# A change to a kernel

A Trainium2 kernel in Tile. Each change is traced through the code before it is run; then its result is given, and at the end why.

## The inputs

From the reference program:

~~~python
D_MODEL = 1024
BATCH = 1
SEQ = 256
DEPTH = 2
N_HYB = (DEPTH + 1) // 2
N_REC = DEPTH // 2
NORM_EPS = 1e-6
CONV_K = 4
D_FF = 2816
D_SSM = D_MODEL
SSM_HEAD_DIM = 64
SSM_HEADS = D_SSM // SSM_HEAD_DIM
SSM_GROUPS = 2
SSM_STATE = 128
SSM_CONV_DIM = D_SSM + 2 * SSM_GROUPS * SSM_STATE
SSD_CHUNK = 128
FOX_HEAD_DIM = 128
FOX_HEADS = 8
D_FOX = FOX_HEADS * FOX_HEAD_DIM
Q_BLOCK = 128
HYB_IN = D_SSM + SSM_CONV_DIM + SSM_HEADS + 3 * D_FOX + FOX_HEADS
D_RNN = D_MODEL
RNN_BLOCKS = 8
RNN_BLOCK = D_RNN // RNN_BLOCKS
RG_LRU_C = 8.0
kernel_name = "hybrid_ssd_fox_rglru_macaron_sandwich"
~~~

The reference program's inputs, by name, type and shape:

~~~text
x: float32 [1, 256, 1024]
norm_g: float32 [2, 6, 1024]
ffn_w_in: float32 [2, 2, 1024, 5632]
ffn_w_out: float32 [2, 2, 2816, 1024]
hyb_w_in: float32 [1, 1024, 5656]
ssm_conv_w: float32 [1, 4, 1536]
ssm_conv_b: float32 [1, 1536]
ssm_dt_bias: float32 [1, 16]
ssm_a_log: float32 [1, 16]
ssm_d: float32 [1, 16]
ssm_norm_g: float32 [1, 1024]
fox_b_f: float32 [1, 8]
hyb_w_out: float32 [1, 2048, 1024]
rec_w_in: float32 [1, 1024, 2048]
rec_conv_w: float32 [1, 4, 1024]
rec_conv_b: float32 [1, 1024]
rec_w_a: float32 [1, 8, 128, 128]
rec_b_a: float32 [1, 1024]
rec_w_x: float32 [1, 8, 128, 128]
rec_b_x: float32 [1, 1024]
rec_lambda: float32 [1, 1024]
rec_w_out: float32 [1, 1024, 1024]
~~~

## The kernel

This version passes the check below. Parts that the changes do not touch are left out, as marked.

~~~python
from contextlib import ExitStack
import concourse.bass as bass
import concourse.tile as tile
from concourse import mybir
from concourse.masks import make_causal_mask, make_identity, make_upper_triangular
from concourse._compat import with_exitstack
F32 = mybir.dt.float32
F32R = mybir.dt.float32r
BF16 = mybir.dt.bfloat16
AF = mybir.ActivationFunctionType
ALU = mybir.AluOpType
AX = mybir.AxisListType
PSUM = bass.MemoryType.PSUM
P = 128
NT = 2
DM = 1024
KT = DM // P
# ... lines 18 to 20 left out
FOX = 8
EPS = 1e-6
NEG = -1e30
SLAB = 1024
NA = 3
# ... lines 26 to 32 stand in the diff
    def out(f):
        plan.append(("O", ph, f, 0))
        if f < NF - DEFER:
            plan.append(("O", ph, f, 1))
        else:
            late.append(f)
    for f in range(NA, NF):
        plan.append(("B", ph, f))
        for _ in range(2 if len(pend) > 1 else 1):
            out(pend.pop(0))
        pend.append(f)
    plan.append(("O", ph, late.pop(0), 1))
    plan += [("O", ph, NF - 1, 0), ("END", ph, 0)]
    return plan + [("O", ph, f, 1) for f in late + [NF - 1]] + [("END", ph, 1)]
def out_plan(ph, n, defer):
    plan = []
    for k in range(n):
        plan.append(("O", ph, k, 0))
        if k < n - defer:
            plan.append(("O", ph, k, 1))
    plan.append(("END", ph, 0))
    return plan + [("O", ph, k, 1) for k in range(n - defer, n)] + [("END", ph, 1)]
# ... lines 55 to 62 stand in the diff
        plan += [("Q", ph, h), ("K", ph, h)]
    return plan + out_plan(ph, 16, DEFER - 1)
def rec_plan(ph):
    plan = [("RA", ph, c, t) for cs in ((0, 1, 2), (3,)) for t in range(NT) for c in cs]
    plan += [("GATE", ph, n) for n in range(8)]
    return plan + out_plan(ph, 8, DEFER - 1)
def slabs_of(op):
# ... lines 70 to 85 stand in the diff
    wp = ctx.enter_context(tc.tile_pool(name="wp", bufs=1))
    work = ctx.enter_context(tc.tile_pool(name="work", bufs=1))
# ... lines 88 to 94 stand in the diff
            n *= size
        clock[0] += n * (1 if rhs.dtype == F32R and n >= 256 else 4) / 2400.0
        pe.matmul(ps, lhsT=lhsT, rhs=rhs, start=start, stop=stop)
    def flip(ps, src):
# ... lines 99 to 106 stand in the diff
        item = [clock[0], gen]
        later.append(item)
        step(item)
    def catch_up():
        while later:
            item = min(later, key=lambda i: i[0])
            if item[0] > clock[0]:
                break
# ... lines 115 to 121 stand in the diff
        return psa.tile([P, 512], F32, name="side")
    xs = []
    for t in range(NT):
        xt = res.tile([P, DM], F32, name=f"x{t}")
        sp.dma_start(xt, x_in[t * P:(t + 1) * P, :])
        xs.append(xt)
    ident = const.tile([P, P], F32, name="ident")
    make_identity(nc, ident)
    plans = []
    for ph, what in enumerate(PHASES):
        plans.append({"ffn": ffn_plan, "hyb": hyb_plan, "rec": rec_plan}[what[0]](ph))
    order, where = [], {}
    for plan in plans:
        for op in plan:
            for key in slabs_of(op):
                if key not in where:
                    where[key] = len(order)
                    order.append(key)
    def slab_src(key):
        kind, ph = key[0], key[1]
        what = PHASES[ph]
        if kind == "I":
            return ffn_in[what[1], what[2], key[2], key[3]]
        if kind == "O":
            if what[0] == "ffn":
                return ffn_out[what[1], what[2], key[2]]
            return (hyb_out if what[0] == "hyb" else rec_out)[key[2]]
        if kind == "V":
            return hyb_v[key[2], key[3]]
        if kind == "RA":
# ... lines 152 to 169 stand in the diff
            late = is_late(key)
            if late and key[1] not in pools:
                break
# ... lines 173 to 195 stand in the diff
        dve.tensor_tensor(dst, ps[:, 0:256], tmp, op=ALU.add)
    def mm_wide(ps, steps):
        n = len(steps)
        for k, (sh, sl, mhl, mh) in enumerate(steps):
            wide = lambda: mm(ps, sh, mhl, k == 0, k == n - 1)
            if k < n - 1:
                wide()
            mm(ps[:, 0:256], sl, mh, False, False)
            if k == n - 1:
# ... lines 205 to 210 stand in the diff
    dve.memset(powers[:, 0:1], -0.5)
    dve.memset(powers[:, 1:2], 0.5)
    def rstd_of(dst, ms, weight):
        pool.tensor_scalar(dst, ms[:, 0:1], ms[:, 1:2], EPS / weight ** 2, op0=ALU.add, op1=ALU.add)
        pool.tensor_tensor(dst, dst, powers[:, 0:1], op=ALU.pow)
    state = {}
    def g_tile(l, j, name):
# ... lines 218 to 231 stand in the diff
            ms = mean_square([xt[:, 0:512], xt[:, 512:1024]], 1.0)
            r = work.tile([P, 1], F32, name="r", bufs=4)
            rstd_of(r, ms, 1.0)
# ... lines 235 to 243 stand in the diff
                flip(ps[:, k * P:(k + 1) * P], xn[h][:, k * P:(k + 1) * P])
            with tc.high_priority(offset=400):
# ... lines 246 to 251 stand in the diff
    def finish(ph, t, acc, weight):
        xt = xs[t]
# ... lines 254 to 268 stand in the diff
                if last:
                    sp.dma_start(out[t * P:(t + 1) * P, cols], xt[:, cols])
# ... lines 271 to 282 stand in the diff
            wc = slice(h * 512, (h + 1) * 512)
            i = 0
# ... lines 285 to 290 stand in the diff
        mm_wide(ps, [(w_[:, 0, c], w_[:, 1, c], xT[:, k, :, :], xT[:, k, 0, :]) for k, (w_, c) in enumerate(cols)])
        return ps
    def a_tile(xT, t, s):
        ps = rot()
        tt = slice(t * P, (t + 1) * P)
        steps = []
        for k in range(KT):
            c = slice((k % 4) * 256, (k % 4 + 1) * 256)
            w = s[k // 4]
            steps.append((xT[:, k, 0, tt], xT[:, k, 1, tt], w[:, :, c], w[:, 0, c]))
        mm_wide(ps, steps)
        return ps
    def run_ffn(ph, plan, xT, weight, hid):
        n_hid = DEFER + 2
        hidden, accs, made = {}, {}, set()
        def hidden_tile(f):
            if f not in hidden:
                hidden[f] = [hid.tile([P, NT * P], F32R, name="hid", bufs=2 * n_hid) for _ in range(2)]
            return hidden[f]
        def hidden_of(f, t, ps):
            if True:
                sg = hid.tile([P, 256], F32, name="sg", bufs=2)
                halves(sg, ps)
# ... lines 314 to 320 stand in the diff
                cols = slice(t * P, (t + 1) * P)
                split_to(ht[0][:, cols], ht[1][:, cols], pt[:, 0:P])
                made.add((f, t))
        for op in plan:
            kind = op[0]
            s = slabs(op)
            catch_up()
            if kind == "A":
                f, t = op[2], op[3]
                until(lambda: (ph, t) in normed)
                spawn(hidden_of(f, t, a_tile(xT, t, s)))
            elif kind == "B":
                f = op[2]
                pg, pu = (b_tile(xT, None, [(s[k // 4], slice((k % 4) * 256 + off, (k % 4) * 256 + off + P))
                                            for k in range(KT)]) for off in (0, P))
                sg = hid.tile([P, 256], F32, name="sg", bufs=2)
                up = hid.tile([P, 256], F32, name="up", bufs=2)
                halves(sg, pg)
                act.activation(sg, sg, func=AF.Silu)
                halves(up, pu)
                dve.tensor_tensor(up, sg, up, op=ALU.mult)
                ht = hidden_tile(f)
                split_to(ht[0], ht[1], up)
                made.update({(f, 0), (f, 1)})
            elif kind == "O":
                f, t = op[2], op[3]
                until(lambda: (f, t) in made)
                if t not in accs:
                    accs[t] = [side(), side()]
# ... lines 350 to 364 left out
    def softplus(dst, u, n, pool_):
# ... lines 366 to 373 left out
        for c in (15, 13, 11, 9, 7, 5, 3):
            dve.scalar_tensor_tensor(e, e, 1.0 / c, s, op0=ALU.add, op1=ALU.mult)
        dve.scalar_tensor_tensor(e, e, 1.0, z, op0=ALU.add, op1=ALU.mult)
        dve.tensor_scalar(s, u, 0.0, None, op0=ALU.max)
        dve.scalar_tensor_tensor(dst, e, 2.0, s, op0=ALU.mult, op1=ALU.add)
    def conv(src, wts, dst):
        act.activation(dst, src, func=AF.Identity, scale=wts[:, 3:4], bias=wts[:, 4:5])
        for j in (2, 1, 0):
            s = 3 - j
            dve.scalar_tensor_tensor(dst[:, s:256], src[:, 0:256 - s], wts[:, j:j + 1], dst[:, s:256],
                                     op0=ALU.mult, op1=ALU.add)
    def over(ap, n):
        return ap.unsqueeze(2).broadcast_to([P, ap.shape[1], n])
    def each(ap, n):
        return ap.unsqueeze(1).broadcast_to([P, n, ap.shape[1]])
    def run_out(ph, op, n, src, accs, parts, mp, slab):
# ... lines 390 to 395 stand in the diff
        if t not in accs:
            accs[t] = [side(), side()]
        out_step(accs[t], k, t, n, parts[k], slab)
    def run_hyb(ph, plan, xT, mp):
        y = mp.tile([P, 8, 256], F32, name="y")
        o = mp.tile([P, 8, 256], F32, name="o")
        dsk = mp.tile([P, 8], F32, name="dsk")
        act.dma_start(dsk, d_rep)
        gs = mp.tile([P, 8], F32, name="gs")
        act.dma_start(gs, ssm_g)
        cs = mp.tile([P, 64], F32, name="cs")
        dt = mp.tile([P, NT, 24], F32, name="dt")
        dec = mp.tile([P, HEADS], F32, name="dec")
        rows = tc.dram_tile([24, 256], F32, name="rows")
        at_pool = tc.tile_pool(name="at", bufs=1)
        at = at_pool.__enter__()
        v = [at.tile([P, DM], F32, name=f"v{t}") for t in range(NT)]
        sd_pool = tc.tile_pool(name="sd", bufs=1)
        sd = sd_pool.__enter__()
        xc = sd.tile([P, 8, 256], F32, name="xc")
# ... lines 416 to 431 stand in the diff
        csT = sd.tile([24, 256], F32, name="csT")
        cbm = sd.tile([P, 4, P], F32, name="cbm")
        btok = sd.tile([P, 2, P], F32, name="btok")
# ... lines 435 to 441 stand in the diff
            for t in range(NT):
                dve.scalar_tensor_tensor(d[:, t, 0:HEADS], dt[:, t, 0:HEADS], -1.0, am, op0=ALU.mult, op1=ALU.mult)
# ... lines 444 to 450 stand in the diff
            mm(ps[:, 24:48], ones, d0f, False, True)
            mm(ps[:, 48:64], ones, d[:, 0, 0:HEADS], True, True)
            dve.tensor_copy(cs, ps[:, 0:64])
            dve.tensor_tensor(dec, cs[:, 48:64], cs[:, 0:HEADS], op=ALU.subtract)
            act.activation(dec, dec, func=AF.Exp)
            pt = temp()
            mm(pt[0:24, 0:P], d[:, 0, :], upper, True, True)
            mm(pt[0:24, P:256], d[:, 1, :], upper, True, False)
            mm(pt[0:24, P:256], d0f, ones, False, True)
            dve.tensor_copy(csT, pt[0:24, 0:256])
# ... lines 461 to 467 stand in the diff
                    c = slice(t * P, (t + 1) * P)
                    j = 2 * t + g
                    mm(ps[:, j * P:(j + 1) * P], bc[:, g, c], bc[:, 2 + g, c], True, True)
            dve.tensor_tensor(cbm, ps.rearrange("p (j c) -> p j c", j=4), each(upper, 4), op=ALU.mult)
            pb = temp()
            for g in range(2):
                flip(pb[:, g * P:(g + 1) * P], bc[:, g, 0:P])
# ... lines 475 to 483 stand in the diff
                px = temp()
                for j in range(4):
                    flip(px[:, j * P:(j + 1) * P], xc[:, 4 * g + j, t * P:(t + 1) * P])
                X.append(sd.tile([P, 8, 64], F32, name=f"X{t}"))
# ... lines 488 to 494 stand in the diff
            act.copy(st, pst.rearrange("p (h c) -> p h c", h=8))
            for q in range(2):
                h0 = 8 * g + 4 * q
                ca = sd.tile([P, 4, 256], F32, name="ca")
                act.dma_start(ca, rows[h0:h0 + 4, :].rearrange("h t -> (h t)").unsqueeze(0).broadcast_to([P, 4 * 256]))
                gm = []
                for t in range(NT):
                    m = sd.tile([P, 4, P], F32, name="gm", bufs=2)
                    for j in range(4):
                        dve.tensor_scalar(m[:, j, :], ca[:, j, t * P:(t + 1) * P], cs[:, 24 * t + h0 + j:24 * t + h0 + j + 1], 0.0,
                                          op0=ALU.subtract, op1=ALU.min)
                    act.activation(m, m, func=AF.Exp)
                    dve.tensor_tensor(m, m, each(cbm[:, 2 * t + g, :], 4), op=ALU.mult)
                    gm.append(m)
# ... lines 509 to 519 stand in the diff
                        mm(py[r, 0:P], X[0][:, h, :], gm[0][:, j, :], True, True)
                        mm(py[r, P:256], X[1][:, h, :], gm[1][:, j, :], True, False)
                        mm(py[r, P:256], st[:, h, :], ce[:, j, :], False, True)
                    sk = at.tile([P, 256], F32, name="src", bufs=2)
                    dve.scalar_tensor_tensor(sk, xc[:, c, :], dsk[:, c:c + 1], py[:, 0:256], op0=ALU.mult, op1=ALU.add)
                    dve.tensor_tensor(y[:, c, :], y[:, c, :], sk, op=ALU.mult)
            done.add(("scan", g))
            tot = at.tile([P, 256], F32, name="src", bufs=2)
            for j in range(4):
                sq = tot if j == 0 else at.tile([P, 256], F32, name="th", bufs=2)
# ... lines 530 to 536 stand in the diff
            rr = at.tile([P, NT], F32, name="rr", bufs=2)
            dve.tensor_scalar(rr, ps[:, 0:NT], 1.0 / 512.0, 4.0 * EPS, op0=ALU.mult, op1=ALU.add)
            pool.tensor_tensor(rr, rr, powers[:, 0:1].broadcast_to([P, NT]), op=ALU.pow)
            dg = []
# ... lines 541 to 547 stand in the diff
            for j in range(4):
                c = 4 * g + j
                dve.scalar_tensor_tensor(y[:, c, :], y[:, c, :], gs[:, c:c + 1], pr[:, 0:256], op0=ALU.mult, op1=ALU.mult)
                done.add(("out", c))
            done.add(("ssd", g))
            if {("ssd", 0), ("ssd", 1)} <= done:
                sd_pool.__exit__(None, None, None)
        def fox(h):
            qT, kT = qk.pop(("Q", h)), qk.pop(("K", h))
            cumf = at.tile([P, 256], F32, name="cumf", bufs=2)
            act.dma_start(cumf, rows[HEADS + h:HEADS + h + 1, :].broadcast_to([P, 256]))
            m = at.tile([P, 3 * P], F32, name="m", bufs=2)
# ... lines 560 to 566 stand in the diff
            dve.scalar_tensor_tensor(m, ps[:, 0:3 * P], 128.0 ** -0.5, m, op0=ALU.mult, op1=ALU.add)
            mx, sm = at.tile([P, 2], F32, name="mx", bufs=2), at.tile([P, 2], F32, name="sm", bufs=2)
            spans = (slice(0, P), slice(P, 3 * P))
            for t, c in enumerate(spans):
                dve.tensor_reduce(mx[:, t:t + 1], m[:, c], axis=AX.X, op=ALU.max, negate=True)
                act.activation(m[:, c], m[:, c], func=AF.Exp, bias=mx[:, t:t + 1], accum_out=sm[:, t:t + 1])
# ... lines 573 to 585 stand in the diff
            mm(po[:, P:256], v[0][:, hc], pT[:, P:2 * P], True, False)
            mm(po[:, P:256], v[1][:, hc], pT[:, 2 * P:3 * P], False, True)
# ... lines 588 to 594 stand in the diff
        for op in plan:
            kind = op[0]
            s = slabs(op)
            catch_up()
# ... lines 599 to 636 stand in the diff
                k = op[2]
                until(lambda: ("out", k) in done)
                run_out(ph, op, 16, y[:, k, :] if k < 8 else o[:, k - 8, :], accs, parts, mp, s[0])
            else:
                finish(ph, op[2], accs[op[2]], 1.0)
    def run_rec(ph, plan, xT, mp):
        hs = mp.tile([P, 8, 256], F32, name="hs")
        gt = mp.tile([P, 8, 256], F32, name="gt")
# ... lines 645 to 650 left out
        act.dma_start(wx, rec_wx)
        hb = lr.tile([P, 8, 2], F32, name="hb")
        dve.tensor_scalar(hb, rv[:, :, 5:7], 0.5, None, op0=ALU.mult)
        lm, ls = lr.tile([P, 8], F32, name="lm"), lr.tile([P, 8], F32, name="ls")
        dve.tensor_scalar(lm, rv[:, :, 7], -1.0, None, op0=ALU.mult)
        softplus(ls, lm, 8, lr)
        dve.tensor_scalar(ls, ls, -4.0, None, op0=ALU.mult)
        xr = lr.tile([P, 8, 256], F32, name="xr")
# ... lines 659 to 666 stand in the diff
            act.copy(xr[:, 2 * c:2 * c + 2, t * P:(t + 1) * P], pt[:, 0:256].rearrange("p (j c) -> p j c", j=2))
            done.add(("x", c, t))
            if {("x", c, 0), ("x", c, 1)} <= done and c % 2:
                spawn(lru(2 * c - 2))
# ... lines 671 to 677 stand in the diff
            a = lr.tile([P, 4, 256], F32, name="a")
            b = lr.tile([P, 4, 256], F32, name="b")
            for j in range(4):
# ... lines 681 to 688 stand in the diff
                act.activation(i[:, j, :], pi[:, 0:256], func=AF.Tanh, scale=0.5, bias=hb[:, n, 1:2])
                dve.tensor_scalar(r[:, j, :], r[:, j, :], 1.0, ls[:, n:n + 1], op0=ALU.add, op1=ALU.mult)
                dve.scalar_tensor_tensor(i[:, j, :], i[:, j, :], 1.0, c[:, j, :], op0=ALU.add, op1=ALU.mult)
            act.activation(a, r, func=AF.Exp)
            act.activation(r, r, func=AF.Tanh, scale=-1.0)
            act.activation(b, a, func=AF.Square)
            dve.scalar_tensor_tensor(b, b, 1.0, r, op0=ALU.add, op1=ALU.mult)
            act.activation(b, b, func=AF.Sqrt, scale=0.25)
            dve.tensor_tensor(b, b, i, op=ALU.mult)
            for j in range(4):
# ... lines 699 to 710 stand in the diff
        for op in plan:
            kind = op[0]
            s = slabs(op)
            catch_up()
# ... lines 715 to 724 stand in the diff
                until(lambda: ("out", k) in done)
                run_out(ph, op, 8, gt[:, k, :], accs, parts, mp, s[0])
            else:
                finish(ph, op[2], accs[op[2]], 1.0)
    def run(ph, xT):
        what = PHASES[ph]
        l, j = gsrc[ph]
        state["g_post"] = g_tile(l, j + 1, "g_post")
        if ph + 1 < len(PHASES):
            state["g_pre"] = g_tile(gsrc[ph + 1][0], gsrc[ph + 1][1], "g_pre")
        with ExitStack() as mine:
            mp = mine.enter_context(tc.tile_pool(name=f"ph{ph}", bufs=1))
            if what[0] == "ffn":
                pools[ph] = mp
# ... lines 739 to 743 left out
    for ph in range(len(PHASES)):
        xT = run(ph, xT)
_OUT = (256, 1024)
def _arrays(inp):
    import numpy as np
    a = {k: np.asarray(v) for k, v in inp.items()}
    c = np.ascontiguousarray
    L = a["ffn_w_in"].shape[0]
    w = a["ffn_w_in"].reshape(L, 2, 2, 4, P, 2, NF, P)
    ffn_in = c(w.transpose(0, 1, 6, 2, 4, 3, 5, 7)).reshape(L, 2, NF, 2, P, SLAB)
    ffn_out = a["ffn_w_out"].reshape(L, 2, NF, P, DM)
    hw = a["hyb_w_in"][0]
    def cols(m):
        n = m.shape[1] // P
        return c(m.reshape(KT, P, n, P).transpose(2, 1, 0, 3)).reshape(n, P, SLAB)
    def wide(m):
# ... lines 760 to 765 stand in the diff
        "x": a["x"].reshape(256, DM),
# ... lines 767 to 775 stand in the diff
        "d_rep": chan(np.repeat(a["ssm_d"][0], 64)[None], 8)[:, :, 0],
        "ssm_g": chan(a["ssm_norm_g"], 8)[:, :, 0],
        "hyb_out": a["hyb_w_out"][0].reshape(16, P, DM),
        "rec_a": wide(rw[:, 1024:]),
        "rec_cols": cols(rw[:, :1024]),
        "rec_vec": np.concatenate([chan(a["rec_conv_w"][0], 8)] + [chan(a[n], 8) for n in
                                  ("rec_conv_b", "rec_b_a", "rec_b_x", "rec_lambda")], axis=2),
        "rec_wa": a["rec_w_a"][0].transpose(1, 0, 2),
        "rec_wx": a["rec_w_x"][0].transpose(1, 0, 2),
        "rec_out": a["rec_w_out"][0].reshape(8, P, DM),
    }
def kernel(**inputs):
    import numpy as np
# ... lines 789 to 791 left out
    arrays, args = {}, []
    for name, a in _arrays(inputs).items():
        a = np.ascontiguousarray(a)
        arrays[f"in_{name}_dram"] = a
        args.append(nc.dram_tensor(f"in_{name}_dram", a.shape, mybir.dt.from_np(a.dtype), kind="ExternalInput").ap())
    args.append(nc.dram_tensor("out_0_dram", _OUT, F32, kind="ExternalOutput").ap())
# ... lines 798 to 801 left out
~~~

## The check

Each version is built for the chip and then run in the instruction-level simulator with its race detector on. The run must end, and the outputs must be finite and agree with the reference within bounds. A version can fail by a data race, a semaphore race, a deadlock, NaN or inf, wrong values, a read of memory that it has not written, or a refusal by the build. The simulator fills memory that was never written with NaN and refuses most reads of bytes that still belong to an earlier tile. Tile gives a tile its slot at its first write; tiles of one tag take their slots in the order in which the code first writes them, while other ready work may be reordered; a deadlock over slots is found when the kernel is built.

## Change 1, to the kernel above

~~~diff
--- before.py
+++ after.py
@@ -26,7 +26,7 @@
 DEFER = 7
 LATE = 5
 LOOKAHEAD = 6
-LAG_NORM, LAG_HID, LAG_RNN = 6.3, 2.6, 2.6
+MARGIN = 0.4
 def ffn_plan(ph):
     plan = [("A", ph, f, t) for t in range(NT) for f in range(NA)]
     pend, late = list(range(NA)), []
@@ -55,8 +55,8 @@
 def hyb_plan(ph):
     plan = []
     for t in range(NT):
-        plan += [("V", ph, c, t) for c in range(3)] + [("DTF", ph, t)]
-    plan += [("V", ph, 3, t) for t in range(NT)]
+        plan += [("V", ph, c, t) for c in range(3)]
+    plan += [("DTF", ph, 0)] + [("V", ph, 3, t) for t in range(NT)]
     plan += [("XBC", ph, c) for c in (8, 9, 10, 11, 0, 1, 2, 3, 4, 5, 6, 7)]
     plan += [("Z", ph, c) for c in range(8)]
     for h in range(FOX):
@@ -70,16 +70,40 @@
     kind, ph = op[0], op[1]
     if kind in ("A", "B", "V", "RA"):
         return [(kind if kind in ("V", "RA") else "I", ph, op[2], j) for j in range(2)]
-    if kind in ("XBC", "Z", "Q", "K", "GATE", "O"):
+    if kind in ("DTF", "XBC", "Z", "Q", "K", "GATE", "O"):
         return [(kind, ph, op[2])]
     return []
 PHASES = (("ffn", 0, 0), ("hyb", 0), ("ffn", 0, 1), ("ffn", 1, 0), ("rec", 0), ("ffn", 1, 1))
 @with_exitstack
 def hybrid_trunk(ctx: ExitStack, tc: tile.TileContext, x_in, norm_g, ffn_in, ffn_out,
-                 hyb_cols, hyb_v, hyb_dtf, conv_s, bias_dtf, a_log, d_rep, ssm_g, hyb_out,
+                 hyb_cols, hyb_v, conv_s, bias_dtf, a_log, d_rep, ssm_g, hyb_out,
                  rec_a, rec_cols, rec_vec, rec_wa, rec_wx, rec_out, out):
     nc = tc.nc
-    pe, act, dve, pool, sp = nc.tensor, nc.scalar, nc.vector, nc.gpsimd, nc.sync
+    pe, sp = nc.tensor, nc.sync
+    clock, later, ready_at = [0.0], [], [0.0]
+    class Timed:
+        def __init__(self, engine, rates):
+            self.engine, self.rates, self.at = engine, rates, 0.0
+        def __getattr__(self, name):
+            call = getattr(self.engine, name)
+            if name not in self.rates:
+                return call
+            def timed(dst, *args, **kw):
+                n = 1
+                for size in dst.shape[1:]:
+                    n *= size
+                fixed, per = self.rates[name]
+                self.at = max(self.at, clock[0], ready_at[0]) + fixed + per * n
+                if not kw.pop("aside", False):
+                    ready_at[0] = self.at + 0.1
+                return call(dst, *args, **kw)
+            return timed
+    act = Timed(nc.scalar, {"copy": (0.1, 0.00083), "activation": (0.2, 0.00083)})
+    dve = Timed(nc.vector, {"tensor_tensor": (0.07, 0.00104), "scalar_tensor_tensor": (0.13, 0.00104),
+                            "tensor_scalar": (0.13, 0.00052), "tensor_copy": (0.07, 0.00052),
+                            "tensor_reduce": (0.4, 0.0), "tensor_tensor_scan": (0.07, 0.00208), "reciprocal": (0.1, 0.006)})
+    pool = Timed(nc.gpsimd, {"tensor_tensor": (0.2, 0.17), "tensor_scalar": (0.2, 0.001),
+                             "scalar_tensor_tensor": (0.2, 0.002)})
     const = ctx.enter_context(tc.tile_pool(name="const", bufs=1))
     res = ctx.enter_context(tc.tile_pool(name="res", bufs=1))
     rawp = ctx.enter_context(tc.tile_pool(name="rawp", bufs=1))
@@ -88,7 +112,6 @@
     psr = ctx.enter_context(tc.tile_pool(name="psr", bufs=4, space=PSUM))
     psa = ctx.enter_context(tc.tile_pool(name="psa", bufs=4, space=PSUM))
     ctx.enter_context(tc.manual_schedule(engines={mybir.EngineType.PE}))
-    clock, later = [0.0], []
     def mm(ps, lhsT, rhs, start, stop):
         n = 1
         for size in rhs.shape[1:]:
@@ -99,8 +122,10 @@
         clock[0] += 0.11
         pe.transpose(ps, src, ident)
     def step(item):
+        ready_at[0] = clock[0] + 0.2
         try:
-            item[0] = clock[0] + next(item[1])
+            next(item[1])
+            item[0] = ready_at[0] + MARGIN
         except StopIteration:
             later.remove(item)
     def spawn(gen):
@@ -115,7 +140,9 @@
             step(item)
     def until(done):
         while not done():
-            step(min(later, key=lambda i: i[0]))
+            item = min(later, key=lambda i: i[0])
+            clock[0] = max(clock[0], item[0])
+            step(item)
     def rot():
         return psr.tile([P, 512], F32, name="rot")
     def side():
@@ -152,18 +179,19 @@
             return rec_a[key[2], key[3]]
         if kind == "GATE":
             return rec_cols[key[2]]
-        return hyb_cols[{"Z": 0, "XBC": 8, "Q": 20, "K": 28}[kind] + key[2]]
+        return hyb_cols[{"Z": 0, "XBC": 8, "Q": 20, "K": 28, "DTF": 36}[kind] + key[2]]
     def is_late(key):
         what = PHASES[key[1]][0]
         return key[0] == "O" and (what == "ffn" or key[2] >= {"hyb": 16, "rec": 8}[what] - LATE)
     split, ready = {}, [0]
     pools, held_pool = {}, []
-    hold = []
-    def behind(ins):
-        for h in hold:
+    hold, norms, splits = [], set(), []
+    def behind(ins, firsts):
+        for h in firsts:
             if h.ins.engine == ins.ins.engine:
                 tc.add_manual_dep(ins.ins, h.ins.name, mybir.DependencyInfo(
-                    mybir.DependencyClass.NoSync, mybir.DependencyReason.DATA), reason="split after the norms")
+                    mybir.DependencyClass.NoSync, mybir.DependencyReason.DATA), reason="norms and splits in turn")
+        return ins
     def prepare(n):
         while ready[0] < min(n, len(order)):
             key = order[ready[0]]
@@ -173,23 +201,19 @@
             ready[0] += 1
             raw = rawp.tile([P, SLAB], F32, name="raw", bufs=4)
             sp.dma_start(raw, slab_src(key))
-            n = 8 if not late else 7 if PHASES[key[1]][0] == "ffn" else LATE
-            w = (pools[key[1]] if late else wp).tile([P, 2, SLAB], F32R, name="w", bufs=n)
-            behind(act.copy(w[:, 0, :], raw))
-            behind(dve.tensor_tensor(w[:, 1, :], raw, w[:, 0, :].bitcast(F32), op=ALU.subtract))
+            slots = 8 if not late else 7 if PHASES[key[1]][0] == "ffn" else LATE
+            w = (pools[key[1]] if late else wp).tile([P, 2, SLAB], F32R, name="w", bufs=slots)
+            hi = behind(act.copy(w[:, 0, :], raw, aside=True), hold)
+            lo = behind(dve.tensor_tensor(w[:, 1, :], raw, w[:, 0, :].bitcast(F32), op=ALU.subtract, aside=True), hold)
+            splits[:] = [hi, lo]
             split[key] = w
     def slabs(op):
         keys = slabs_of(op)
         if keys:
-            prepare(max(where[k] for k in keys) + 1 + LOOKAHEAD)
+            if is_late(keys[0]):
+                until(lambda: op[1] in pools)
+            prepare(max(where[k] for k in keys) + 1 + (0 if norms else LOOKAHEAD))
         return [split[k] for k in keys]
-    def mm3(ps, pairs):
-        n = 3 * len(pairs)
-        i = 0
-        for lh, ll, rh, rl in pairs:
-            for a, b in ((lh, rh), (lh, rl), (ll, rh)):
-                mm(ps, a, b, i == 0, i == n - 1)
-                i += 1
     def halves(dst, ps):
         tmp = work.tile([P, 256], F32, name="half", bufs=2)
         act.copy(tmp, ps[:, 256:512])
@@ -205,6 +229,7 @@
                 wide()
             elif k == n // 2 - 1:
                 catch_up()
+        ready_at[0] = clock[0] + 0.2
     def split_to(hi, lo, src):
         return act.copy(hi, src), dve.tensor_tensor(lo, src, hi.bitcast(F32), op=ALU.subtract)
     powers = const.tile([P, 2], F32, name="powers")
@@ -218,14 +243,14 @@
         g = work.tile([P, DM], F32, name=name, bufs=1)
         sp.dma_start(g, norm_g[l, j:j + 1, :].broadcast_to([P, DM]))
         return g
-    def mean_square(src_halves, weight):
+    def mean_square(src_halves, weight, firsts=()):
         ms = work.tile([P, 2], F32, name="ms", bufs=4)
         for h, src in enumerate(src_halves):
             junk = work.tile([P, 512], BF16, name="junk", bufs=1)
-            act.activation(junk, src, func=AF.Square, scale=1.0 / (32.0 * weight), accum_out=ms[:, h:h + 1])
+            behind(act.activation(junk, src, func=AF.Square, scale=1.0 / (32.0 * weight), accum_out=ms[:, h:h + 1]), firsts)
         return ms
     normed = set()
-    def pre_norm(ph, t, xT, lag):
+    def pre_norm(ph, t, xT):
         xt = xs[t]
         xn = []
         with tc.high_priority(offset=400):
@@ -235,9 +260,9 @@
             for h in range(2):
                 cols = slice(h * 512, (h + 1) * 512)
                 xn.append(work.tile([P, 512], F32, name="xn", bufs=3))
-                held = dve.scalar_tensor_tensor(xn[h], xt[:, cols], r, state["g_pre"][:, cols], op0=ALU.mult, op1=ALU.mult)
-        hold[:] = [held]
-        yield lag
+                dve.scalar_tensor_tensor(xn[h], xt[:, cols], r, state["g_pre"][:, cols], op0=ALU.mult, op1=ALU.mult)
+        norms.add((ph, t))
+        yield
         for h in range(2):
             ps = rot()
             for k in range(4):
@@ -246,6 +271,7 @@
                 dst = [xT[:, 4 * h:4 * h + 4, j, t * P:(t + 1) * P] for j in range(2)]
                 held = split_to(dst[0], dst[1], ps.rearrange("p (k c) -> p k c", k=4))
         hold[:] = held
+        norms.discard((ph, t))
         normed.add((ph, t))
     def new_xT():
         return res.tile([P, KT, 2, NT * P], F32R, name="xT")
@@ -254,15 +280,17 @@
         last = ph == len(PHASES) - 1
         upto = [where[k] for op in (plans[ph + 1][:2 * NA] if not last else []) for k in slabs_of(op)]
         prepare(max(upto, default=0) + 1)
+        ready_at[0] = clock[0] + 0.2
         with tc.high_priority(offset=400):
-            ms = mean_square(acc, weight)
+            firsts = splits + hold
+            ms = mean_square(acc, weight, firsts)
             r = work.tile([P, 1], F32, name="r", bufs=4)
             rstd_of(r, ms, weight)
             hg = []
             for h in range(2):
                 cols = slice(h * 512, (h + 1) * 512)
                 hg.append(work.tile([P, 512], F32, name="xn", bufs=3))
-                dve.tensor_tensor(hg[h], acc[h], state["g_post"][:, cols], op=ALU.mult)
+                behind(dve.tensor_tensor(hg[h], acc[h], state["g_post"][:, cols], op=ALU.mult), firsts)
             for h in range(2):
                 cols = slice(h * 512, (h + 1) * 512)
                 dve.scalar_tensor_tensor(xt[:, cols], hg[h], r, xt[:, cols], op0=ALU.mult, op1=ALU.add)
@@ -271,12 +299,12 @@
         if not last:
             if t == 0:
                 state["xT_next"] = new_xT()
-            spawn(pre_norm(ph + 1, t, state["xT_next"], LAG_NORM))
+            spawn(pre_norm(ph + 1, t, state["xT_next"]))
     gsrc = [(0, 0), (0, 2), (0, 4), (1, 0), (1, 2), (1, 4)]
     state["g_pre"] = g_tile(0, 0, "g_pre")
     xT = new_xT()
     for t in range(NT):
-        spawn(pre_norm(0, t, xT, 0.0))
+        spawn(pre_norm(0, t, xT))
     def out_step(acc, k, t, n, act_hl, w):
         cols = slice(t * P, (t + 1) * P)
         for h in range(2):
@@ -285,6 +313,31 @@
             for a, b in ((0, 0), (0, 1), (1, 0)):
                 mm(acc[h], act_hl[a][:, cols], w[:, b, wc], k == 0 and i == 0, k == n - 1 and i == 2)
                 i += 1
+    def b_one(xT, w):
+        ps = rot()
+        n = 0
+        for k in range(KT):
+            c = slice(k * P, (k + 1) * P)
+            for a, b in ((0, 0), (0, 1), (1, 0)):
+                mm(ps[:, 0:256], w[:, a, c], xT[:, k, b, :], n == 0, n == 3 * KT - 1)
+                n += 1
+            if k == KT // 2 - 1:
+                catch_up()
+        ready_at[0] = clock[0] + 0.2
+        return ps[:, 0:256]
+    def a_one(xT, t, s):
+        ps = rot()
+        tt = slice(t * P, (t + 1) * P)
+        n = 0
+        for k in range(KT):
+            c = slice((k % 4) * 256, (k % 4 + 1) * 256)
+            for a, b in ((0, 0), (0, 1), (1, 0)):
+                mm(ps[:, 0:256], xT[:, k, a, tt], s[k // 4][:, b, c], n == 0, n == 3 * KT - 1)
+                n += 1
+            if k == KT // 2 - 1:
+                catch_up()
+        ready_at[0] = clock[0] + 0.2
+        return ps[:, 0:256]
     def b_tile(xT, w, cols=None):
         ps = rot()
         cols = cols or [(w, slice(k * P, (k + 1) * P)) for k in range(KT)]
@@ -314,7 +367,7 @@
                 h32 = hid.tile([P, 256], F32, name="h32", bufs=2)
                 act.activation(h32[:, 0:P], sg[:, 0:P], func=AF.Silu)
                 dve.tensor_tensor(h32[:, P:256], h32[:, 0:P], sg[:, P:256], op=ALU.mult)
-                yield LAG_HID
+                yield
                 pt = rot()
                 flip(pt[:, 0:P], h32[:, P:256])
                 ht = hidden_tile(f)
@@ -390,6 +443,7 @@
         k, t = op[2], op[3]
         if k not in parts:
             keep = k >= n - DEFER + 1
+            until(lambda: not keep or ph in pools)
             parts[k] = [(pools[ph] if keep else mp).tile([P, 256], F32R, name="os", bufs=2 * DEFER - 2 if keep else 4)
                         for _ in range(2)]
             split_to(parts[k][0], parts[k][1], src)
@@ -416,16 +470,11 @@
         bc = sd.tile([P, 4, 256], F32, name="bc")
         cw = sd.tile([P, 12, 5], F32, name="cw")
         act.dma_start(cw, conv_s)
-        dve.tensor_scalar(cw, cw, 0.5, None, op0=ALU.mult)
         bias = sd.tile([P, 24], F32, name="bias")
         act.dma_start(bias, bias_dtf.broadcast_to([P, 24]))
         am = sd.tile([P, HEADS], F32, name="am")
         act.dma_start(am, a_log.broadcast_to([P, HEADS]))
         act.activation(am, am, func=AF.Exp)
-        wd = sd.tile([P, KT, 24], F32, name="wd")
-        act.dma_start(wd, hyb_dtf)
-        wdh, wdl = sd.tile([P, KT, 24], F32R, name="wdh"), sd.tile([P, KT, 24], F32R, name="wdl")
-        split_to(wdh, wdl, wd)
         u = sd.tile([P, NT, 24], F32, name="u")
         d = sd.tile([P, NT, 24], F32, name="d")
         d0f = sd.tile([P, 24], F32, name="d0f")
@@ -435,7 +484,15 @@
         accs, parts, qk, done = {}, {}, {}, set()
         def temp():
             return rot() if accs else side()
-        def gates():
+        def gates(praw):
+            ut = sd.tile([24, 256], F32, name="ut")
+            dve.tensor_copy(ut, praw[0:24, :])
+            yield
+            pu = temp()
+            for t in range(NT):
+                clock[0] += 0.11
+                pe.transpose(pu[:, 24 * t:24 * t + 24], ut[:, t * P:(t + 1) * P], ident[0:24, 0:24])
+            dve.tensor_tensor(u, pu[:, 0:48].rearrange("p (t c) -> p t c", t=NT), each(bias, NT), op=ALU.add)
             fcol = slice(HEADS, HEADS + FOX)
             dve.tensor_scalar(u[:, :, fcol], u[:, :, fcol], -1.0, None, op0=ALU.mult)
             softplus(dt.rearrange("p t c -> p (t c)"), u.rearrange("p t c -> p (t c)"), NT * 24, sd)
@@ -444,7 +501,7 @@
             dve.tensor_scalar(d[:, :, fcol], dt[:, :, fcol], -1.0, None, op0=ALU.mult)
             dve.memset(d0f[:, 0:HEADS], 0.0)
             dve.tensor_copy(d0f[:, fcol], d[:, 0, fcol])
-            yield 6.0
+            yield
             ps = temp()
             mm(ps[:, 0:24], upper, d[:, 0, :], True, True)
             mm(ps[:, 24:48], upper, d[:, 1, :], True, False)
@@ -461,7 +518,7 @@
             act.dma_start(rows, csT)
             done.add("gates")
         def weights_cb():
-            yield 4.0
+            yield
             ps = temp()
             for t in range(NT):
                 for g in range(2):
@@ -475,9 +532,9 @@
             act.copy(btok, pb[:, 0:256].rearrange("p (g c) -> p g c", g=2))
             done.add("cb")
         def ssd(g):
-            yield 4.0
+            yield
             while not {"gates", "cb", ("scan", g - 1)} <= done | {("scan", -1)}:
-                yield 0.5
+                yield
             hs = slice(8 * g, 8 * g + 8)
             X = []
             for t in range(NT):
@@ -488,7 +545,7 @@
                 dve.tensor_tensor(X[t], px.rearrange("p (h c) -> p h c", h=8), over(dt[:, t, hs], 64), op=ALU.mult)
             dX = sd.tile([P, 8, 64], F32, name="dX")
             dve.tensor_tensor(dX, X[0], over(dec[:, hs], 64), op=ALU.mult)
-            yield 2.6
+            yield
             pst = temp()
             mm(pst, btok[:, g, :], dX.rearrange("p h c -> p (h c)"), True, True)
             st = sd.tile([P, 8, 64], F32, name="dX")
@@ -509,11 +566,11 @@
                 ce = ca[:, :, P:256]
                 act.activation(ce, ce, func=AF.Exp)
                 dve.tensor_tensor(ce, ce, each(bc[:, 2 + g, P:256], 4), op=ALU.mult)
-                yield 6.0
+                yield
                 for jj in range(2):
                     c = 4 * g + 2 * q + jj
                     while ("z", c) not in done:
-                        yield 0.5
+                        yield
                     py = temp()
                     for k in range(2):
                         h, j, r = 4 * q + 2 * jj + k, 2 * jj + k, slice(64 * k, 64 * k + 64)
@@ -530,7 +587,7 @@
                 act.activation(sq, y[:, 4 * g + j, :], func=AF.Square)
                 if j:
                     dve.tensor_tensor(tot, tot, sq, op=ALU.add)
-            yield 3.5
+            yield
             ps = temp()
             for t in range(NT):
                 mm(ps[:, t:t + 1], tot[:, t * P:(t + 1) * P], ones[:, 0:1], True, True)
@@ -541,7 +598,7 @@
             for t in range(NT):
                 dg.append(at.tile([P, P], F32, name="dg", bufs=2))
                 dve.tensor_scalar(dg[t], ident, rr[:, t:t + 1], None, op0=ALU.mult)
-            yield 2.0
+            yield
             pr = temp()
             for t in range(NT):
                 mm(pr[:, t * P:(t + 1) * P], ones, dg[t], True, True)
@@ -560,7 +617,7 @@
             c0, c1 = HEADS + h, 24 + HEADS + h
             dve.scalar_tensor_tensor(m[:, 0:P], mask3[:, 0:P], cs[:, c0:c0 + 1], cumf[:, 0:P], op0=ALU.add, op1=ALU.subtract)
             dve.scalar_tensor_tensor(m[:, P:3 * P], mask3[:, P:3 * P], cs[:, c1:c1 + 1], cumf, op0=ALU.add, op1=ALU.subtract)
-            yield 1.5
+            yield
             ps = temp()
             mm(ps[:, 0:P], qT[:, 0:P], kT[:, 0:P], True, True)
             mm(ps[:, P:3 * P], qT[:, P:256], kT, True, True)
@@ -573,13 +630,13 @@
             dve.reciprocal(sm, sm)
             for t, c in enumerate(spans):
                 dve.tensor_scalar(m[:, c], m[:, c], sm[:, t:t + 1], None, op0=ALU.mult)
-            yield 4.0
+            yield
             pt = temp()
             for j in range(3):
                 flip(pt[:, j * P:(j + 1) * P], m[:, j * P:(j + 1) * P])
             pT = at.tile([P, 3 * P], F32, name="pT", bufs=2)
             act.copy(pT, pt[:, 0:3 * P])
-            yield 1.0
+            yield
             hc = slice(h * P, (h + 1) * P)
             po = temp()
             mm(po[:, 0:P], v[0][:, hc], pT[:, 0:P], True, True)
@@ -588,7 +645,8 @@
             act.copy(o[:, h, :], po[:, 0:256])
             done.add(("out", 8 + h))
             if h == FOX - 1:
-                until(lambda: {("ssd", 0), ("ssd", 1)} <= done)
+                while not {("ssd", 0), ("ssd", 1)} <= done:
+                    yield
                 at_pool.__exit__(None, None, None)
                 held_pool.append(tc.tile_pool(name=f"late{ph}", bufs=1))
                 pools[ph] = held_pool[0].__enter__()
@@ -599,38 +657,28 @@
             if kind == "V":
                 c, t = op[2], op[3]
                 until(lambda: (ph, t) in normed)
-                halves(v[t][:, c * 256:(c + 1) * 256], a_tile(xT, t, s))
+                act.copy(v[t][:, c * 256:(c + 1) * 256], a_one(xT, t, s))
             elif kind == "DTF":
-                t = op[2]
-                tt = slice(t * P, (t + 1) * P)
-                ps = rot()
-                mm3(ps[:, 0:24], [(xT[:, k, 0, tt], xT[:, k, 1, tt], wdh[:, k, :], wdl[:, k, :]) for k in range(KT)])
-                dve.tensor_tensor(u[:, t, :], ps[:, 0:24], bias, op=ALU.add)
-                if t == NT - 1:
-                    spawn(gates())
+                spawn(gates(b_one(xT, s[0])))
             elif kind == "XBC":
                 c = op[2]
-                src = at.tile([P, 256], F32, name="src", bufs=2)
-                halves(src, b_tile(xT, s[0]))
                 h = at.tile([P, 256], F32, name="hc", bufs=2)
-                th = at.tile([P, 256], F32, name="th", bufs=2)
-                conv(src, cw[:, c, :], h)
-                act.activation(th, h, func=AF.Tanh)
-                dve.scalar_tensor_tensor(xc[:, c, :] if c < 8 else bc[:, c - 8, :], th, 1.0, h, op0=ALU.add, op1=ALU.mult)
+                conv(b_one(xT, s[0]), cw[:, c, :], h)
+                act.activation(xc[:, c, :] if c < 8 else bc[:, c - 8, :], h, func=AF.Silu)
                 if c == 11:
                     spawn(weights_cb())
                 elif c in (3, 7):
                     spawn(ssd(c // 4))
             elif kind == "Z":
                 c = op[2]
-                halves(y[:, c, :], b_tile(xT, s[0]))
+                zp = b_one(xT, s[0])
                 th = at.tile([P, 256], F32, name="th", bufs=2)
-                act.activation(th, y[:, c, :], func=AF.Tanh, scale=0.5)
-                dve.scalar_tensor_tensor(y[:, c, :], th, 1.0, y[:, c, :], op0=ALU.add, op1=ALU.mult)
+                act.activation(th, zp, func=AF.Tanh, scale=0.5)
+                dve.scalar_tensor_tensor(y[:, c, :], th, 1.0, zp, op0=ALU.add, op1=ALU.mult)
                 done.add(("z", c))
             elif kind in ("Q", "K"):
                 qk[(kind, op[2])] = at.tile([P, 256], F32, name="qk", bufs=4)
-                halves(qk[(kind, op[2])], b_tile(xT, s[0]))
+                act.copy(qk[(kind, op[2])], b_one(xT, s[0]))
                 if kind == "K":
                     spawn(fox(op[2]))
             elif kind == "O":
@@ -659,8 +707,8 @@
         accs, parts, done = {}, {}, set()
         def turn(c, t, ps):
             xa = lr.tile([P, 256], F32, name="xa", bufs=2)
-            halves(xa, ps)
-            yield 1.3
+            act.copy(xa, ps)
+            yield
             pt = rot()
             for j in range(2):
                 flip(pt[:, j * P:(j + 1) * P], xa[:, j * P:(j + 1) * P])
@@ -671,7 +719,7 @@
         def lru(n0):
             nn = slice(n0, n0 + 4)
             while n0 and "scan" not in done:
-                yield 0.5
+                yield
             c = lr.tile([P, 4, 256], F32, name="c")
             r = lr.tile([P, 4, 256], F32, name="r")
             i = lr.tile([P, 4, 256], F32, name="i")
@@ -681,8 +729,8 @@
                 conv(xr[:, n0 + j, :], rv[:, n0 + j, :], c[:, j, :])
             for j in range(4):
                 n = n0 + j
-                yield LAG_RNN
-                pr, pi = side(), side()
+                yield
+                pr, pi = (rot(), rot()) if accs else (side(), side())
                 mm(pr[:, 0:256], wa[:, n, :], c[:, j, :], True, True)
                 mm(pi[:, 0:256], wx[:, n, :], c[:, j, :], True, True)
                 act.activation(r[:, j, :], pr[:, 0:256], func=AF.Tanh, scale=0.5, bias=hb[:, n, 0:1])
@@ -699,12 +747,13 @@
                 dve.tensor_tensor_scan(hs[:, n0 + j, :], a[:, j, :], b[:, j, :], 0.0, op0=ALU.mult, op1=ALU.add)
             done.add("scan")
             while ("gate", n0 + 3) not in done:
-                yield 0.5
+                yield
             act.activation(gt[:, nn, :], gt[:, nn, :], func=AF.Gelu_apprx_tanh)
             dve.tensor_tensor(gt[:, nn, :], gt[:, nn, :], hs[:, nn, :], op=ALU.mult)
             done.update(("out", n) for n in range(n0, n0 + 4))
             if n0 == 4:
-                until(lambda: ("out", 0) in done)
+                while ("out", 0) not in done:
+                    yield
                 lr_pool.__exit__(None, None, None)
                 held_pool.append(tc.tile_pool(name=f"late{ph}", bufs=1))
                 pools[ph] = held_pool[0].__enter__()
@@ -715,10 +764,10 @@
             if kind == "RA":
                 c, t = op[2], op[3]
                 until(lambda: (ph, t) in normed)
-                spawn(turn(c, t, a_tile(xT, t, s)))
+                spawn(turn(c, t, a_one(xT, t, s)))
             elif kind == "GATE":
                 n = op[2]
-                halves(gt[:, n, :], b_tile(xT, s[0]))
+                act.copy(gt[:, n, :], b_one(xT, s[0]))
                 done.add(("gate", n))
             elif kind == "O":
                 k = op[2]
@@ -760,6 +809,7 @@
         n = m.shape[1] // 256
         return c(m.reshape(2, 4, P, n, 256).transpose(3, 0, 2, 1, 4)).reshape(n, 2, P, SLAB)
     z, xbc, dt, q, k, v, f = np.split(hw, np.cumsum([1024, 1536, 16, 1024, 1024, 1024]), axis=1)
+    dtf = np.concatenate([dt, f, np.zeros((DM, P - 24), np.float32)], axis=1)
     rw = a["rec_w_in"][0]
     chan = lambda m, n: m.reshape(-1, n, P).transpose(2, 1, 0)
     return {
@@ -767,9 +817,8 @@
         "norm_g": a["norm_g"],
         "ffn_in": ffn_in,
         "ffn_out": ffn_out,
-        "hyb_cols": np.concatenate([cols(z), cols(xbc), cols(q), cols(k)]),
+        "hyb_cols": np.concatenate([cols(z), cols(xbc), cols(q), cols(k), cols(dtf)]),
         "hyb_v": wide(v),
-        "hyb_dtf": np.concatenate([dt, f], axis=1).reshape(KT, P, 24).transpose(1, 0, 2),
         "conv_s": np.concatenate([chan(a["ssm_conv_w"][0], 12), chan(a["ssm_conv_b"][0][None], 12)], axis=2),
         "bias_dtf": np.concatenate([a["ssm_dt_bias"], a["fox_b_f"]], axis=1),
         "a_log": a["ssm_a_log"],
~~~

### Trace

1. The hunks, in order.
 - The `LAG_*` constants go; `MARGIN = 0.4` comes in.
 - `hyb_plan` has one DTF op, after V c=0..2 for both t; `slabs_of` gives it a slab.
 - `Timed` wraps act, dve and pool and keeps a modelled finish time `at` per engine.
 - `step` sets a generator's next time from `ready_at`; `until` moves `clock` forward.
 - `slab_src` maps DTF to index 36; `behind` takes `firsts`; splits carry `aside=True`.
 - `slabs` waits for late pools; `mm3` is removed.
 - `finish` orders its norms behind `splits + hold`; `pre_norm` loses its lag.
 - `b_one` and `a_one` use 256 PSUM columns and three products per k.
 - `run_out` waits for the pool; `gates` transposes `ut`; cw scaling, `wd` and `bias` use change.
 - Fixed lags become bare `yield`; two `until` calls inside generators become yield loops.
 - V, XBC, Z, Q, K, RA and GATE read PSUM directly; `lru` may take `rot()`.
 - The host builds `dtf` padded to 128 columns.

2. Wrapper legality. `timed(dst, *args, **kw)` needs the destination first; every printed call passes it so. `aside` goes only to `act.copy` and `dve.tensor_tensor`, both in `rates`, so `kw.pop` removes it. `act.dma_start` and `dve.memset` are not in `rates` and pass through.

3. DTF data. `cols(z)`, xbc, q, k give 8+12+8+8 = 36 blocks, so index 36 is `cols(dtf)`. `b_one` writes [128, 256]; `praw[0:24, :]` holds dt and f rows. `ut` [24, 256] is written whole, each transpose gives 128 by 24 into `pu[:, 24t:24t+24]`, and the add reads 48 written columns with `each(bias, NT)`. Every byte has a writer.

4. Arithmetic. `b_one` sums (hi,hi), (hi,lo), (lo,hi), start at n=0 and stop at 23. `a_one` does the same with sides swapped. Without the 0.5 on `cw`, `Silu(h)` equals the old (tanh(h/2)+1)·h/2. `conv` and Z give VectorE one PSUM tensor input each; the Trainium skill's PSUM page allows at most one. Values close.

5. Could the generator loops spin? A bare poll gets clock + 0.2 + 0.4, so `catch_up` breaks and `until` rotates. At O ops all Z are done, so ssd and fox can end. The nested `until` calls are gone, so no running generator is re-entered.

6. Could `behind` in `finish` make a cycle? Its firsts are earlier splits. At END 0 of hyb, wp holds O9, O10, I0..I5, which is 8; I5 takes O8's slot, and O8's t=1 read was issued (10 are undeferred). For rec, O1, O2, I0..I5 replaces O0. No cycle.

7. Late slabs: `until(lambda: op[1] in pools)` precedes `prepare`, so `split[k]` exists. fox 7 closes `at` only after both ssd are done. `lru` with live accs takes rot, leaving the four psa slots to the accumulators.

8. The remaining question is slots under the new PE order, since PE is under `manual_schedule` and its order follows the modelled times. Tag `qk` has 4 slots: Q0, K0, Q1, K1. Q2's `act.copy(qk[...], b_one(...))` needs the slot that `mm(ps[:, 0:P], qT...)` of fox 0 releases. Until that copy runs, Q2's rot bank is held. Q2, K2, Q3, K3 would hold all 4 rot banks. If fox 0's product is issued after the first matmul of Q4, PE waits on a bank whose release stands behind it on PE. Previously `yield 1.5` put that product at most a tile later.

9. The limit. A `b_one` is 24 × 256/2400 = 2.56 us. From the end of K0 to the start of Q4 there are Q1, K1, Q2, K2, Q3, K3: about 15.4 us, plus a few us of generator matmuls. Fox 0's next step is at `ready_at + 0.4`, and `ready_at` follows `dve.at`, which keeps any backlog. So the question is the modelled backlog at K0.

10. XBC trip. Identity on act costs 0.2 + 256×0.00083 = 0.41, plus 0.1. Three `scalar_tensor_tensor` cost about 0.395 + 0.1 each, ending near 2.0. Silu ends near 2.4, ready 2.5. The next slab's split starts at `max(self.at, clock[0], ready_at[0])`: act 2.5 + 0.95 = 3.46. The next Identity starts no earlier than act.at. The period is 3.46 against 2.56, so the backlog grows about 0.9 per op, near 10.8 over 12 ops. Main-line ops never wait for the model, and no `until` runs from here to the first O.

11. Additions. The third segment of `gates` and `weights_cb` add a few us and cost PE about 1.6. `ssd(0)`'s first segment adds about 2. Its next holds eight `tensor_scalar` at 0.2 + 0.1, two Exp and two multiplies of 512 columns, then the `ce` work: about 8. That one falls due about ten us after the first, near the start of Z. The backlog there is about 20.

12. Z trip: tanh 0.41, multiply 0.4, gaps, then split 0.95: act period 1.95, so about 0.6 recovers per op, 5 over eight. A further ssd segment of about 10 falls due near the end of Z. At K0 the backlog is about 15 to 23 after Q0 and K0 recover about 1.1 each. Fox's two mask operations add nearly 1, and the margin 0.4.

13. So fox 0's product comes roughly 16 to 24 us after K0, against a window near 15 to 18. Run by hand: Q1, K1 copy freely; Q2, K2, Q3, K3 stop in rot; Q4 needs a fifth bank; QK(0) is still in `later`. Later heads meet the same window with `ssd(1)` adding its 8 us segments while each fox adds about 3. Some lines of `softplus`, of small cost, are out of sight, so the sum is an estimate; the direction is firm, the crossing is not exact.

14. Could Tile reorder out of it? Act and DVE work can, but tiles of `qk` are first written in code order, and PE keeps its printed order, so Q2's copy cannot proceed without QK(0).

15. Other tags. `tot` in `src` has 2 slots, but `ssd(0)`'s next step comes before `ssd(1)` reaches its `sk` writes. `gm` and `ca` are reused only after the same generator's matmuls. `xa` with 2 slots has three rot banks of slack, since `turn`'s own transposes take the fourth.

16. Weighing. Values, initialisation and operand rules close. The one open danger is the `qk`/rot wait in the hybrid phase, where the modelled backlog probably exceeds what four `qk` slots and four rot banks allow. The forecast is a slot deadlock found at build; should the backlog stay just under the window, the version passes.

Verdict before the run: it deadlocks (chance of passing: 45 in 100).

### Result

The version deadlocked.

~~~text
DeadlockException: Deadlock detected!
Tile g_post_4429 (needed by I-4430, InstDMACopy from kernel.py::244) is waiting for a slot of tag 'g_post' (without tag= or offset=, a tile's tag is its name) of pool 'work' (bufs=1); all of that tag's slots are held by g_post_1937.
Tile g_pre_4431 (needed by I-4432, InstDMACopy from kernel.py::244) is waiting for a slot of tag 'g_pre' (without tag= or offset=, a tile's tag is its name) of pool 'work' (bufs=1); all of that tag's slots are held by g_pre_1939.
Tile cumf_3526 (needed by I-3527, InstDMACopy from kernel.py::615) is waiting for a slot of tag 'cumf' (without tag= or offset=, a tile's tag is its name) of pool 'at' (bufs=2); all of that tag's slots are held by cumf_3315, cumf_3384.
Tile m_3317 (needed by I-3318, InstTensorScalarPtr from kernel.py::99) is waiting for a slot of tag 'm' (without tag= or offset=, a tile's tag is its name) of pool 'at' (bufs=2); all of that tag's slots are held by m_3179, m_3248.
Tile ca_3746 (needed by I-3747, InstDMACopy from kernel.py::556) is waiting for a slot of tag 'ca' (without tag= or offset=, a tile's tag is its name) of pool 'sd' (bufs=1); all of that tag's slots are held by ca_3146.
Tile qk_3256 (needed by I-3282, InstTensorCopy from kernel.py::99) is waiting for a slot of tag 'qk' (without tag= or offset=, a tile's tag is its name) of pool 'at' (bufs=4); all of that tag's slots are held by qk_3080, qk_3112, qk_3187, qk_3219.
Tile rot_3395 (needed by I-3396, InstMatmult from kernel.py::120) is waiting for a slot of tag 'rot' (without tag= or offset=, a tile's tag is its name) of pool 'psr' (bufs=4); all of that tag's slots are held by rot_3257, rot_3289, rot_3326, rot_3358.
Tile w_3533 (needed by I-3534, InstTensorCopy from kernel.py::99) is waiting for a slot of tag 'w' (without tag= or offset=, a tile's tag is its name) of pool 'wp' (bufs=8); all of that tag's slots are held by w_3184, w_3216, w_3253, w_3285, w_3322, w_3354, w_3391, w_3423.
[cut]
~~~

## Trying a fix

Steps 8, 9 and 13 found it. qk_3256, Q2's, waits on four held qk tiles; rot_3257, rot_3289, rot_3326 and rot_3358 are Q2 to K3; rot_3395, Q4's, stops PE before fox 0's product. m_3317 likewise awaits fox 0's transposes. The message is cut.

~~~diff
--- before.py
+++ after.py
@@ -622,4 +622,5 @@
             mm(ps[:, 0:P], qT[:, 0:P], kT[:, 0:P], True, True)
             mm(ps[:, P:3 * P], qT[:, P:256], kT, True, True)
+            done.add(("qk", h))
             dve.scalar_tensor_tensor(m, ps[:, 0:3 * P], 128.0 ** -0.5, m, op0=ALU.mult, op1=ALU.add)
             mx, sm = at.tile([P, 2], F32, name="mx", bufs=2), at.tile([P, 2], F32, name="sm", bufs=2)
@@ -635,4 +636,5 @@
             for j in range(3):
                 flip(pt[:, j * P:(j + 1) * P], m[:, j * P:(j + 1) * P])
+            done.add(("probs", h))
             pT = at.tile([P, 3 * P], F32, name="pT", bufs=2)
             act.copy(pT, pt[:, 0:3 * P])
@@ -678,4 +680,6 @@
                 done.add(("z", c))
             elif kind in ("Q", "K"):
+                need = ("qk" if kind == "Q" else "probs", op[2] - 2)
+                until(lambda: op[2] < 2 or need in done)
                 qk[(kind, op[2])] = at.tile([P, 256], F32, name="qk", bufs=4)
                 act.copy(qk[(kind, op[2])], b_one(xT, s[0]))
~~~

Before Q of head h, PE now has the product of head h-2, so two qk slots have their releases ahead; before K, its transposes too, which free m. The waits run on the main line, and all Z are done, so no generator is re-entered. No tile is added. The risk is a later slot wait in the output or recurrent phase that this deadlock hid, such as xa with two slots; its modelled lag seems small enough. Chance of passing: 72 in 100.

The patched version passed the check.

The run confirms that the two waits end the slot deadlock and that no later slot fault stops the check; the patched version was not run on a chip. The patch cures the fault for the check. It gives up issuing Q of a head before the product of the head two earlier, or K before that head's transposes. Neither wait was tested alone. `h32` and `xa`, with two slots each, still depend on modelled lags.

## Why change 1 failed

The deciding rule comes from the code and the message: PE keeps the code's order under `manual_schedule`, so a slot that only a later PE product releases cannot free a matmul in front of it. The fixed `yield 1.5` of the earlier kernel protected these lines by bounding the lag; `ready_at[0] + MARGIN` carries the modelled backlog and has no such bound.

On a chip. The build stops while the instructions are being ordered, so no program exists and nothing reaches a chip.

The trace in hindsight. Step 8 decided it. It left out `m`, whose two slots wait on fox's transposes.

Two small counts are off. Step 11's "cost PE about 1.6": the printed matmuls and flips give about 0.79 for the third segment of `gates` and 1.07 for `weights_cb`, about 1.9. Step 12's "recover about 1.1 each": act takes 0.31 + 0.1 + 0.95 = 1.36 of 2.56, so 1.2. Neither changes the conclusion. Step 15 says that `gm` and `ca` are reused only after the same generator's matmuls; `ssd(1)` also takes them over from `ssd(0)`, and what orders that reuse is its wait for `("scan", 0)`, which `ssd(0)` adds to `done` after its matmuls are issued.

The backlog of 15 to 23 in steps 12 and 13 was an estimate, with `softplus` lines left out; the result settles that the window was overrun. The patched version passed with step 15's `xa` order unchanged.

To carry over. When a change replaces fixed lags by modelled finish times on an engine kept in code order, count how many main-line tiles can be issued before the matmul that frees a shared tag's oldest slot, and compare that with the tag's slots plus the PSUM tiles waiting behind it.
